# A change to a kernel

A Trainium2 kernel in Tile for eight cores. Each change is traced through the code before it is run; then its result is given, and at the end why.

## The inputs

From the reference program:

~~~python
D_MODEL = 1024
BATCH = 1
SEQ = 256
DEPTH = 1
ATT_HEAD_DIM = 64
ATT_HEADS = 8
ATT_GROUPS = ((128, 1), (512, 4), (2048, 16))
N_ATT_GROUPS = 3
ATT_QK_WIDTH = N_ATT_GROUPS * ATT_HEADS * ATT_HEAD_DIM
ATT_OUT_WIDTH = ATT_HEADS * ATT_HEAD_DIM
ATT_BLOCK = 128
NEG_INF = -1e30
HG_HEADS = 8
HG_EXPAND = 128
HG_WIDTH = HG_HEADS * HG_EXPAND
HG_HEAD_V = HG_WIDTH // HG_HEADS
HG_CHUNK = 32
RMS_EPS = 1e-6
SPLIT_SIZES = (ATT_QK_WIDTH,) * 3 + (HG_WIDTH,) * 4 + (D_MODEL,) * 2
N_IN = 3 * ATT_QK_WIDTH + 4 * HG_WIDTH + 2 * D_MODEL
N_EXPERTS = 64
TOP_K = 8
N_EXPERT_GROUPS = 8
TOPK_GROUPS = 4
EXPERT_FF = 256
SHARED_FF = 256
ROUTED_SCALE = 2.5
MOE_BLOCK = 512
PLE_DIM = 256
LN_EPS = 1e-5
DEEPNORM_ALPHA = (2.0 * DEPTH) ** 0.25
DEEPNORM_BETA = (8.0 * DEPTH) ** -0.25
kernel_name = 'hybrid_dilated_attn_hgrn2_moe_block'
~~~

The reference program's inputs, by name, type and shape, before any split over the cores:

~~~text
x: bfloat16 [1, 256, 1024]
p: bfloat16 [1, 1, 256, 256]
w_in: bfloat16 [1, 1024, 10752]
hgrn_lb_logits: bfloat16 [2, 1024]
hgrn_norm_w: bfloat16 [1, 1024]
w_branch_att: bfloat16 [1, 512, 1024]
w_branch_hgrn: bfloat16 [1, 1024, 1024]
w_out: bfloat16 [1, 1024, 1024]
ln1_w: bfloat16 [1, 1024]
ln1_b: bfloat16 [1, 1024]
router_w: bfloat16 [1, 1024, 64]
router_bias: bfloat16 [1, 64]
expert_w_gate: bfloat16 [1, 64, 1024, 256]
expert_w_up: bfloat16 [1, 64, 1024, 256]
expert_w_down: bfloat16 [1, 64, 256, 1024]
shared_w_gate: bfloat16 [1, 1024, 256]
shared_w_up: bfloat16 [1, 1024, 256]
shared_w_down: bfloat16 [1, 256, 1024]
ple_gate_w: bfloat16 [1, 1024, 1024]
ple_proj_w: bfloat16 [1, 256, 1024]
ln2_w: bfloat16 [1, 1024]
ln2_b: bfloat16 [1, 1024]
~~~

## The kernel

This version passes the check below. Parts that the changes do not touch are left out, as marked.

~~~python
import ml_dtypes
import numpy as np
import concourse.bass as bass
from concourse import mybir
AX = ("core_a", "core_b", "hbm")
BF = mybir.dt.bfloat16
F32 = mybir.dt.float32
OP = mybir.AluOpType
AF = mybir.ActivationFunctionType
GROUP = [list(range(8))]
ALPHA = 2.0 ** 0.25
CAP = 64
# ... lines 13 to 29 left out
def _bias_tables():
    q = np.arange(128)[:, None]
    k = np.arange(128)[None, :]
    tab = np.zeros((8, 128, 3, 2, 128), np.float32)
# ... lines 34 to 41 left out
def _consts():
    p = np.arange(128)
    parts = {}
    parts["ident"] = np.eye(128)
    parts["amask"] = ((p[:, None] // 32 == p[None, :] // 32) & (p[:, None] <= p[None, :])).astype(np.float32)
    parts["bmask"] = (p[:, None] // 32 == np.arange(4)[None, :]).astype(np.float32)
    rst = np.ones((128, 256))
# ... lines 49 to 51 left out
    parts["selw"] = (np.arange(135)[None, :] - 7 == 8 * (p[:, None] % 16)).astype(np.float32)
    parts["iota"] = np.broadcast_to(np.arange(1, CAP + 1)[None, :], (128, CAP))
    offs = {}
    o = 0
    for n, v in parts.items():
# ... lines 57 to 60 left out
def kernel(tc, ins, outs):
    nc = tc.nc
    pid = nc.sync.partition_id()
    pid_g = nc.gpsimd.partition_id()
    pid_v = nc.vector.partition_id()
    cnp, coff = _consts()
    c_dram = nc.inline_tensor(cnp)
    b_dram = nc.inline_tensor(_bias_tables().astype(ml_dtypes.bfloat16))
    p_ = np.arange(128)
    g4_dram = nc.inline_tensor(((p_[:, None] // 4 == p_[None, :] // 4) / 1024.0).astype(np.float32))
    ET = mybir.EngineType
    SYNC = mybir.DependencyInfo(mybir.DependencyClass.Sync, mybir.DependencyReason.DATA)
# ... lines 73 to 82 stand in the diff
            return pool.tile(list(shape), dt, name=name, tag=TAGS.get(name, name))
        def ps():
            return pp.tile([128, 512], F32, name="ps", tag="ps")
        def pc():
            return pp.tile([128, 512], F32, name="pc", tag="pc")
        act, dve, pe, pool_e, sync = nc.scalar, nc.vector, nc.tensor, nc.gpsimd, nc.sync
        AXX = mybir.AxisListType.X
        nc.scalar.preload_act_table_set("natural_log_exp_and_others")
        cst = sb("cst", [128, cnp.shape[1]])
        act.dma_start(out=cst[:], in_=c_dram[:, :])
        def C(n):
# ... lines 94 to 101 stand in the diff
            return i
        x_sb = sb("x_sb", [128, 2, 1024])
        xd = ins["x"][0]
        xr = xd.rearrange("(t p) d -> p t d", p=128)
        load(x_sb[:, 0], xr[:, 0], 0)
        load(x_sb[:, 1], xr[:, 1], 0)
        lbl = sb("lbl", [128, 2])
        gain = sb("gain", [128, 1])
        act.dma_start(out=lbl[:], in_=ins["hgrn_lb_logits"].rearrange("o c -> c o"))
        act.dma_start(out=gain[:], in_=ins["hgrn_norm_w"].rearrange("o c -> c o"))
        g4 = sb("g4", [128, 128], F32)
        act.dma_start(out=g4[:], in_=g4_dram[:, :])
        win = ins["w_in"][0].rearrange("(k p) c -> p k c", p=128)
        w_fq = sb("w_fq", [128, 2, 8, 128])
        w_ig = sb("w_ig", [128, 2, 8, 128])
        w_gg = sb("w_gg", [128, 2, 8, 128])
        wst = {"f": w_fq[:, 0], "qh": w_fq[:, 1], "i": w_ig[:, 0], "g": w_ig[:, 1], "ga": w_gg[:, 0], "gh": w_gg[:, 1]}
        for n, base in (("f", 5632), ("qh", 4608), ("i", 6656), ("g", 7680)):
            load(wst[n], win[:, :, bass.ds(pid * 128 + base, 128)], 4)
        wqkv = sb("wqkv", [128, 8, 9, 64])
        order = [(0, 0), (0, 1), (1, 0), (1, 1), (0, 2), (1, 2), (2, 0), (2, 1), (2, 2)]
        for j, (typ, g) in enumerate(order):
            load(wqkv[:, :, j, :], win[:, :, bass.ds(pid * 64 + typ * 1536 + g * 512, 64)], 4)
            if j == 5:
                atb = sb("atb", [128, 1920])
                btab = atb[:, 0:768]
                P1 = atb[:, 768:1536]
                P0 = atb[:, 1536:1920]
                load(btab, b_dram[bass.ds(pid, 1), :, :].rearrange("o p c -> p (o c)"), 4)
        for n, base in (("ga", 8704), ("gh", 9728)):
            load(wst[n], win[:, :, bass.ds(pid * 128 + base, 128)])
# ... lines 133 to 187 stand in the diff
        pool_e.memset(plf[:], 0.0)
        def sig(out, in_, shape, name):
            t = pool.tile(list(shape), F32, name=name, tag="sgtmp", bufs=3)
            a = t[:]
            act.activation(a, in_, AF.Exp, scale=-1.0)
# ... lines 193 to 198 stand in the diff
            for kk in range(2):
                for t in range(2):
                    pe.matmul(t_[:, kk * 256 + t * 128: kk * 256 + (t + 1) * 128],
                              x_sb[:, t, (2 * k2 + kk) * 128:(2 * k2 + kk + 1) * 128], ident, start=True, stop=True)
            dst = xT[:, 2 * k2:2 * k2 + 2, :].rearrange("p k t -> p (k t)")
            if k2 % 2:
                act.copy(dst, t_[:])
            else:
                dve.tensor_copy(dst, t_[:])
        def stat(wfn, t_):
            for k in range(8):
                pe.matmul(t_[:, 0:256], wfn(k), xT[:, k, :], start=k == 0, stop=k == 7)
            return t_
# ... lines 212 to 216 left out
        sig(lb[:], lbd[:], [128, 1], "lbt")
        dve.tensor_scalar(oml[:], lb[:], -1.0, 1.0, OP.mult, OP.add)
# ... lines 219 to 221 left out
        pf = stat(lambda k: wst["f"][:, k, :], ps())
        sf = sb("sf", [128, 256], F32)
        sig(sf[:], pf[:, 0:256], [128, 256], "sft")
        lnf = sb("lnf", [128, 256], F32)
        act.activation(lnf[:], sf[:], AF.Ln, bias=lb[:, 0:1], scale=oml[:, 0:1])
        key = sb("key", [128, 256], F32)
        dve.tensor_scalar(key[:], sf[:], noml[:, 0:1], oml[:, 0:1], OP.mult, OP.add)
        bcum = sb("bcum", [128, 256], F32)
        dve.tensor_tensor_scan(out=bcum[:], data0=C("rst"), data1=lnf[:], initial=0.0, op0=OP.mult, op1=OP.add)
        eb = sb("eb", [128, 256], F32)
        enb = sb("enb", [128, 256], F32)
        act.activation(enb[:], bcum[:], AF.Exp, scale=-1.0)
        act.activation(eb[:], bcum[:], AF.Exp)
        pq = stat(lambda k: wst["qh"][:, k, :], ps())
        ki = sb("ki", [128, 256])
        dve.tensor_tensor(out=ki[:], in0=key[:], in1=enb[:], op=OP.mult)
        qd = sb("qd", [128, 256])
        dve.tensor_tensor(out=qd[:], in0=pq[:, 0:256], in1=eb[:], op=OP.mult)
        ke = sb("ke", [128, 256])
        dve.tensor_tensor(out=ke[:].rearrange("p (c j) -> p c j", j=32), in0=ki[:].rearrange("p (c j) -> p c j", j=32),
                          in1=eb[:].rearrange("p (c j) -> p c j", j=32)[:, :, 31:32].broadcast_to([128, 8, 32]), op=OP.mult)
        pi = ps()
        for t in range(2):
            for k in range(8):
                pe.matmul(pi[:, t * 128:(t + 1) * 128], xT[:, k, t * 128:(t + 1) * 128], wst["i"][:, k, :], start=k == 0, stop=k == 7)
        si = sb("si", [128, 256], F32)
# ... lines 248 to 285 stand in the diff
                dve.tensor_copy(St[:, 1, :], kv)
            else:
                dve.scalar_tensor_tensor(out=St[:, c + 1, :], in0=St[:, c, :], scalar=eb[:, 32 * c + 31:32 * c + 32], in1=kv, op0=OP.mult, op1=OP.add)
            o_ = 32 * ((c + 1) % 4)
            pe.matmul(pO[(c + 1) // 4][:, o_:o_ + 32], St[:, c + 1, :], qd[:, 32 * c + 32:32 * c + 64], start=False, stop=True, skip_group_check=True)
        def half_a(t):
            hs_ = slice(t * 128, (t + 1) * 128)
            act.activation(sq[:, hs_], pO[t][:, 0:128], AF.Square)
            dve.tensor_tensor(out=og[:, hs_], in0=pO[t][:, 0:128], in1=gs[:, hs_], op=OP.mult)
        def half_b(t, pM):
            hs_ = slice(t * 128, (t + 1) * 128)
# ... lines 297 to 339 stand in the diff
                pe.matmul(pv[:, t * 192:(t + 1) * 192], xT[:, k, t * 128:(t + 1) * 128], wqkv[:, k, 6:9, :].rearrange("p g c -> p (g c)"),
                          start=k == 0, stop=k == 7)
        mx = sb("mx", [128, 4], F32)
        nm = sb("nm", [128, 2], F32)
        den = sb("den", [128, 4], F32)
# ... lines 345 to 356 stand in the diff
        dve.tensor_scalar(dg[:, 1, :], ident, den[:, 1:2], None, OP.mult)
# ... lines 358 to 363 stand in the diff
                if tri == 0:
                    src, dd = P0[:, j * 128:(j + 1) * 128], dg[:, 0, :]
                else:
                    jj = (tri - 1) * 3 + j
# ... lines 368 to 397 stand in the diff
            pe.matmul(pbh[:, 0:256], wh[:, k, :], yhg_all[:, k, :], start=k == 0, stop=k == 7)
        m1 = sb("m1", [128, 256], F32)
        dve.tensor_tensor(out=m1[:], in0=pbh[:, 0:256], in1=sgh[:], op=OP.mult)
        pba = ps()
        for k in range(4):
            pe.matmul(pba[:, 0:256], wa[:, k, :], yat_all[:, k, :], start=k == 0, stop=k == 3)
        m2 = sb("m2", [128, 256], F32)
        dve.tensor_tensor(out=m2[:], in0=pba[:, 0:256], in1=sga[:], op=OP.mult)
        mg = sb("mg", [128, 256])
        dve.tensor_tensor(out=mg[:], in0=m1[:], in1=m2[:], op=OP.add)
        pt1 = sb("pt1", [128, 2, 1024])
        for b in range(2):
            for n in range(2):
# ... lines 411 to 434 stand in the diff
            pre = sb(tag + "pre", [128, 256], F32)
            st = sb(tag + "st", [128, 2], F32)
# ... lines 437 to 442 stand in the diff
            dve.tensor_copy(ms[:], pst[:, 0:2])
            nv = sb(tag + "nv", [128, 1], F32)
            dve.scalar_tensor_tensor(out=nv[:], in0=ms[:, 0:1], scalar=ms[:, 0:1], in1=ms[:, 1:2], op0=OP.mult, op1=OP.subtract)
            rs = sb(tag + "rs", [128, 1], F32)
            act.activation(rs[:], nv[:], AF.Ln, scale=-1.0, bias=eps[:, 1:2])
# ... lines 448 to 453 stand in the diff
        pp_ = pc()
        for k in range(2):
            for t in range(2):
                pe.matmul(pp_[:, k * 256 + t * 128:k * 256 + (t + 1) * 128], p_sb[:, t, k * 128:(k + 1) * 128], ident, start=True, stop=True)
        act.copy(pT[:].rearrange("p k t -> p (k t)"), pp_[:])
        ppj = pc()
        for b in range(2):
            for k in range(2):
# ... lines 462 to 482 stand in the diff
            for k in range(8):
                pe.matmul(pl[:, b * 72:(b + 1) * 72], x1T4[:, 128 * b:128 * b + 128, k], rw9[:, k, :], start=k == 0, stop=k == 7)
        sc = sb("sc", [128, 2, 72], F32)
        sig(sc[:].rearrange("p b e -> p (b e)"), pl[:, 0:144], [128, 144], "sct")
        for b in range(2):
            for n in range(2):
                t_ = pc()
# ... lines 490 to 507 stand in the diff
        def tt(name, shape, a, b, op):
            t_ = sb(name, shape, F32)
            dve.tensor_tensor(out=t_[:], in0=a, in1=b, op=op)
            return t_
        h1 = tt("h1", [128, 18, 4], s8[:, :, 0:4], s8[:, :, 4:8], OP.max)
        l1 = tt("l1", [128, 18, 4], s8[:, :, 0:4], s8[:, :, 4:8], OP.min)
        h2 = tt("h2", [128, 18, 2], h1[:, :, 0:2], h1[:, :, 2:4], OP.max)
        a2 = tt("a2", [128, 18, 2], h1[:, :, 0:2], h1[:, :, 2:4], OP.min)
        b2 = tt("b2", [128, 18, 2], l1[:, :, 0:2], l1[:, :, 2:4], OP.max)
        l2 = tt("l2", [128, 18, 2], a2[:], b2[:], OP.max)
        h3 = tt("h3", [128, 18, 1], h2[:, :, 0:1], h2[:, :, 1:2], OP.max)
        a3 = tt("a3", [128, 18, 1], h2[:, :, 0:1], h2[:, :, 1:2], OP.min)
        b3 = tt("b3", [128, 18, 1], l2[:, :, 0:1], l2[:, :, 1:2], OP.max)
        l3 = tt("l3", [128, 18, 1], a3[:], b3[:], OP.max)
        gsc = tt("gsc", [128, 2, 9], h3[:].rearrange("p (b g) o -> p b (g o)", b=2), l3[:].rearrange("p (b g) o -> p b (g o)", b=2), OP.add)
# ... lines 523 to 525 left out
        gm = tt("gm", [128, 2, 9], gsc[:], top[:, :, 3:4].broadcast_to([128, 2, 9]), OP.is_ge)
        pen = sb("pen", [128, 18], F32)
        dve.tensor_scalar(pen[:], gm[:].rearrange("p b g -> p (b g)"), 1.0, 1e30, OP.subtract, OP.mult)
        selm = tt("selm", [128, 18, 8], s8, pen[:].rearrange("p (g o) -> p g o", o=1).broadcast_to([128, 18, 8]), OP.add)
# ... lines 530 to 534 left out
        dve.tensor_tensor(out=ml[:], in0=selm2[:, :, 64:72], in1=top8[:, :, 7:8].broadcast_to([128, 2, 8]), op=OP.is_ge)
        mk = tt("mk", [128, 2, 72], selm2, top8[:, :, 7:8].broadcast_to([128, 2, 72]), OP.is_ge)
        ppos = ps()
        pe.matmul(ppos[:, 0:8], C("upper"), ml[:, 0, :], start=True, stop=True)
        pe.matmul(ppos[:, 8:16], ones[:], ml[:, 0, :], start=True, stop=False)
        pe.matmul(ppos[:, 8:16], C("upper"), ml[:, 1, :], start=False, stop=True)
        posm = sb("posm", [128, 16])
        dve.scalar_tensor_tensor(out=posm[:], in0=ppos[:, 0:16], scalar=1.0, in1=ml[:].rearrange("p b e -> p (b e)"), op0=OP.add, op1=OP.mult)
        Pm = sb("Pm", [128, 2, 8 * CAP])
        Pm3 = Pm[:].rearrange("p b (e s) -> p (b e) s", e=8)
# ... lines 545 to 574 stand in the diff
            t_ = ps()
            for i in range(2):
                e = 2 * pr + i
                for j in range(4):
# ... lines 579 to 585 stand in the diff
            sig(hsg[:], gv, [128, 2, 128], f"hsgt{pr}")
            dve.tensor_tensor(out=hsg[:], in0=gv, in1=hsg[:], op=OP.mult)
            hT = sb(f"hT{pr}", [128, 2, 128])
            dve.tensor_tensor(out=hT[:], in0=uv, in1=hsg[:], op=OP.mult)
            hTs[pr] = hT
        def down(pr):
            hT = hTs[pr]
            for n in range(2):
                py = ps()
                for f in range(2):
                    for i in range(2):
                        pe.matmul(py[64 * i:64 * i + 64, :], hT[:, i, f * 64:(f + 1) * 64], wed[2 * pr + i][:, f, n * 512:(n + 1) * 512],
                                  start=f == 0, stop=f == 1, skip_group_check=True)
                if n:
# ... lines 600 to 644 stand in the diff
        with tc.collective(replica_groups=GROUP, shared_outs=[yall[:]], sems=1) as cc:
            inc = cc.remote_dma_broadcast_einops(yall[:], yo[:], remote_sem=cc.sems[0], repeat="R p f -> S p R f")
            cc.wait_inc(cc.sems[0], inc, acquire=[yall[:]])
        od = outs[0][0].rearrange("(s t) (q c) -> (t q) s c", s=8, q=4)
        sync.dma_start(out=od, in_=yall[:])
~~~

## The check

Each version is built for the chip and then run in the instruction-level simulator with its race detector on. The run must end, and the outputs must be finite and agree with the reference within bounds. A version can fail by a data race, a semaphore race, a deadlock, NaN or inf, wrong values, a read of memory that it has not written, or a refusal by the build. The simulator fills memory that was never written with NaN and refuses most reads of bytes that still belong to an earlier tile. Tile gives a tile its slot at its first write; tiles of one tag take their slots in the order in which the code first writes them, while other ready work may be reordered; a deadlock over slots is found when the kernel is built. The race detector takes semaphore waits and drains, with what follows from them, as order. Queue order serves between TensorE's matmuls and transposes, except in the row-tile case below; on another engine it does not order a compute instruction's write after an earlier compute instruction's read, whatever the distance. It also counts as data races, when nothing orders them, two engines on one PSUM bank and 32-partition quadrant, reads included; two matmuls from different row tiles of one tiling mode into one bank and quadrant; and two Pool instructions in which different Q7 cores both read or both write the same 16 partitions, the cores being counted from each operand's start partition. A wait on an engine's compute instruction covers its earlier compute instructions. Most reads of SBUF or PSUM bytes last written under another tensor's name are refused, padding included.

## Change 1, to the kernel above

~~~diff
--- before.py
+++ after.py
@@ -73,10 +73,10 @@
     with tc.sbuf_pool(name="sb", bufs=1) as pool, tc.psum_pool(name="ps", bufs=4) as pp, \
             tc.manual_schedule(engines={ET.PE, ET.Activation, ET.DVE, ET.SP, ET.Pool}):
         TAGS = {}
-        for tag, names in {"U1": "wqkv Y", "T0": "x_sb rcv1 x1tok yall", "U2": "xT x1Ta", "T2": "yhg_all pt2", "T3": "yat_all rcv2",
+        for tag, names in {"U1": "wqkv Y", "T0": "x_sb rcv1 x1tok yall", "U2": "xT x1Ta", "T2": "yhg_all xT2", "T3": "yat_all",
                            "F0": "sf hsg0", "F1": "lnf hsg1", "F2": "key hsg2", "F3": "bcum hsg3", "F4": "enb l1pre", "F5": "si l1junk",
                            "F6": "sg l2pre", "F7": "og l2junk", "F8": "rr plg", "F9": "m1 shs", "G0": "Vm Pm", "G1": "St Pg", "G2": "PT PgT",
-                           "W4": "w_fq wd4", "W5": "w_ig wd5", "W6": "w_gg wd6", "W7": "wah wd7", "W3": "atb wd3"}.items():
+                           "W4": "w_fq wd4", "W5": "w_ig wd5", "W6": "w_gg wd6", "W7": "wah wd7", "W3": "atb wd3", "Q0": "wo pt20", "Q1": "St2 pt21", "Q2": "eb rcv20", "Q3": "pt1 rcv21"}.items():
             for n in names.split():
                 TAGS[n] = tag
         def sb(name, shape, dt=BF):
@@ -94,8 +94,10 @@
             o, w = coff[n]
             return cst[:, o:o + w]
         issued = []
-        def load(dst, src, depth=3):
+        def load(dst, src, depth=3, gate=None):
             i = sync.dma_start(out=dst, in_=src)
+            if gate is not None:
+                tc.add_manual_dep(i.ins, gate.ins.name, SYNC)
             if depth and len(issued) >= depth:
                 tc.add_manual_dep(i.ins, issued[-depth].ins.name, SYNC)
             issued.append(i)
@@ -133,55 +135,25 @@
         wah = sb("wah", [128, 2, 8, 128])
         wa = wah[:, 0, 0:4]
         wh = wah[:, 1]
-        load(wh, ins["w_branch_hgrn"][0].rearrange("(p k) c -> p k c", p=128))
-        load(wa, ins["w_branch_att"][0].rearrange("(p k) c -> p k c", p=128))
-        wo = sb("wo", [128, 1024])
-        load(wo[:], ins["w_out"][0])
-        x_own = sb("x_own", [128, 256])
-        load(x_own[:], xd[bass.ds(pid * 32, 32), :].rearrange("t (q c) -> (t q) c", q=4), 4)
-        lnp = {}
-        for n in ("ln1_w", "ln1_b"):
-            lnp[n] = sb(n, [128, 256])
+        load(wa, ins["w_branch_att"][0].rearrange("(p k) c -> p k c", p=128), 4)
+        load(wh, ins["w_branch_hgrn"][0].rearrange("(p k) c -> p k c", p=128), 4)
+        weg, weu, wed = [], [], []
+        def load_e(lst, nm, e, **kw):
+            t = sb(f"{nm}{e}", [128, 8, 256])
+            load(t[:], ins[nm][0, e].rearrange("(k p) c -> p k c", p=128), **kw)
+            lst.append(t)
+        def bcast_rows(n):
             h = ins[n].rearrange("o (q c) -> (o q) c", q=4)
-            load(lnp[n][:], bass.AP(tensor=h.tensor, offset=h.offset, ap=[[0, 32], [256, 4], [1, 256]]), 5)
-        rw = sb("rw", [128, 8, 64])
-        load(rw[:], ins["router_w"][0].rearrange("(k p) c -> p k c", p=128), 6)
-        rb = sb("rb", [128, 64])
-        h = ins["router_bias"]
-        load(rb[:], bass.AP(tensor=h[0].tensor, offset=h[0].offset, ap=[[0, 128], [1, 64]]), 5)
-        p_sb = sb("p_sb", [128, 2, 256])
-        load(p_sb[:], ins["p"][0, 0].rearrange("(t p) d -> p t d", p=128), 5)
-        wpp = sb("wpp", [128, 2, 128])
-        load(wpp[:], ins["ple_proj_w"][0].rearrange("(k p) c -> p k c", p=128), 5)
-        weg, weu, wed = [], [], []
-        def load_gu(e):
-            for lst, nm in ((weg, "expert_w_gate"), (weu, "expert_w_up")):
-                t = sb(f"{nm}{e}", [128, 8, 256])
-                load(t[:], ins[nm][0, e].rearrange("(k p) c -> p k c", p=128))
-                lst.append(t)
-        for e in range(4):
-            load_gu(e)
-        wpg = sb("wpg", [128, 8, 128])
-        load(wpg[:], ins["ple_gate_w"][0].rearrange("(k p) c -> p k c", p=128))
-        wsg = sb("wsg", [128, 8, 32])
-        load(wsg[:], ins["shared_w_gate"][0].rearrange("(k p) c -> p k c", p=128))
-        wsu = sb("wsu", [128, 8, 32])
-        load(wsu[:], ins["shared_w_up"][0].rearrange("(k p) c -> p k c", p=128))
-        wsd = sb("wsd", [32, 1024])
-        load(wsd[:], ins["shared_w_down"][0])
-        for n in ("ln2_w", "ln2_b"):
-            lnp[n] = sb(n, [128, 256])
-            h = ins[n].rearrange("o (q c) -> (o q) c", q=4)
-            load(lnp[n][:], bass.AP(tensor=h.tensor, offset=h.offset, ap=[[0, 32], [256, 4], [1, 256]]))
-        for e in range(4, 8):
-            load_gu(e)
+            return bass.AP(tensor=h.tensor, offset=h.offset, ap=[[0, 32], [256, 4], [1, 256]])
         eps = sb("eps", [128, 2], F32)
+        ones = sb("ones", [128, 128])
+        dve.memset(ones[:], 1.0)
+        wrm = sb("wrm", [128, 512])
+        dve.memset(wrm[:], 0.0)
         dve.memset(eps[:, 0:1], 1e-6)
         dve.memset(eps[:, 1:2], 1e-5)
         mean128 = sb("mean128", [128, 128])
         dve.memset(mean128[:], 1.0 / 128)
-        ones = sb("ones", [128, 128])
-        dve.memset(ones[:], 1.0)
         rb9 = sb("rb9", [128, 72], F32)
         rw9 = sb("rw9", [128, 8, 72])
         plf = sb("plf", [128, 2, 1024])
@@ -193,6 +165,11 @@
             act.activation(a, a, AF.Ln, bias=1.0)
             act.activation(out, a, AF.Exp, scale=-1.0)
         ident = C("ident")
+        def warm(n, bank):
+            t_ = bank()
+            for _ in range(n):
+                pe.matmul(t_[:], ones[:], wrm[:], start=True, stop=True)
+        warm(6, pc)
         xT = sb("xT", [128, 8, 256])
         for k2 in range(4):
             t_ = ps()
@@ -248,38 +225,47 @@
         sig(si[:], pi[:, 0:256], [128, 256], "sit")
         V = sb("V", [128, 2, 128])
         dve.tensor_tensor(out=V[:].rearrange("p t v -> p (t v)"), in0=pi[:, 0:256], in1=si[:], op=OP.mult)
+        pg = stat(lambda k: wst["g"][:, k, :], ps())
         pA = ps()
         for t in range(2):
             pe.matmul(pA[:, t * 128:(t + 1) * 128], ki[:, t * 128:(t + 1) * 128], qd[:, t * 128:(t + 1) * 128], start=True, stop=True)
+        p01 = stat(lambda k: wqkv[:, k, 0:2, :].rearrange("p g c -> p (g c)"), pc())
         pK = pc()
         for t in range(2):
             pe.matmul(pK[:, t * 128:(t + 1) * 128], ke[:, t * 128:(t + 1) * 128], ident, start=True, stop=True)
         keT = sb("keT", [128, 256])
         act.copy(keT[:], pK[:, 0:256])
+        q01 = sb("q01", [128, 256])
+        act.activation(q01[:], p01[:, 0:256], AF.Copy, scale=0.125)
         Vm = sb("Vm", [128, 2, 4, 128])
-        for t in range(2):
-            dve.tensor_tensor(out=Vm[:, t], in0=V[:, t:t + 1, :].broadcast_to([128, 4, 128]),
+        def make_vm(eng, t):
+            eng.tensor_tensor(out=Vm[:, t], in0=V[:, t:t + 1, :].broadcast_to([128, 4, 128]),
                               in1=C("bmask").rearrange("p (j o) -> p j o", o=1).broadcast_to([128, 4, 128]), op=OP.mult)
+        make_vm(dve, 0)
+        make_vm(pool_e, 1)
         AT = sb("AT", [128, 2, 128])
         dve.tensor_tensor(out=AT[:], in0=pA[:, 0:256].rearrange("p (t c) -> p t c", t=2),
                           in1=C("amask").rearrange("p (o c) -> p o c", o=1).broadcast_to([128, 2, 128]), op=OP.mult)
-        pg = stat(lambda k: wst["g"][:, k, :], ps())
+        pk01 = stat(lambda k: wqkv[:, k, 2:4, :].rearrange("p g c -> p (g c)"), pc())
         sg = sb("sg", [128, 256], F32)
         sig(sg[:], pg[:, 0:256], [128, 256], "sgt")
+        k01 = sb("k01", [128, 256])
+        act.copy(k01[:], pk01[:, 0:256])
         St = sb("St", [128, 8, 128])
-        pKVs = []
-        for t in range(2):
-            pKV = pc()
-            pe.matmul(pKV[:], keT[:, t * 128:(t + 1) * 128], Vm[:, t].rearrange("p j v -> p (j v)"), start=True, stop=True)
-            pKVs.append(pKV)
-        pO = [ps(), ps()]
-        for t in range(2):
-            pe.matmul(pO[t][:, 0:128], V[:, t, :], AT[:, t, :], start=True, stop=False, skip_group_check=True)
         yhg = sb("yhg", [128, 256])
         sq = sb("sq", [128, 256])
         og = sb("og", [128, 256], F32)
         rr = sb("rr", [128, 256], F32)
         gs = sb("gs", [128, 256], F32)
+        pKVs = []
+        pO = []
+        for t in range(2):
+            pKV = pc()
+            pe.matmul(pKV[:], keT[:, t * 128:(t + 1) * 128], Vm[:, t].rearrange("p j v -> p (j v)"), start=True, stop=True)
+            pKVs.append(pKV)
+            pOt = ps()
+            pe.matmul(pOt[:, 0:128], V[:, t, :], AT[:, t, :], start=True, stop=False, skip_group_check=True)
+            pO.append(pOt)
         def state(c):
             kv = pKVs[c // 4][:, (c % 4) * 128:(c % 4 + 1) * 128]
             if c == 0:
@@ -297,43 +283,40 @@
             pe.matmul(pM[:, 0:128], mean128[:], sq[:, hs_], start=True, stop=True)
             act.activation(rr[:, hs_], pM[:, 0:128], AF.Ln, bias=eps[:, 0:1])
             act.activation(rr[:, hs_], rr[:, hs_], AF.Exp, scale=-0.5)
+        def half_c(t):
+            hs_ = slice(t * 128, (t + 1) * 128)
             dve.tensor_tensor(out=yhg[:, hs_], in0=og[:, hs_], in1=rr[:, hs_], op=OP.mult)
-        qT = sb("qT", [64, 3, 256])
-        kT = sb("kT", [64, 3, 256])
         for c in range(4):
             state(c)
         dve.scalar_tensor_tensor(out=gs[:], in0=pg[:, 0:256], scalar=gainf[:, 0:1], in1=sg[:], op0=OP.mult, op1=OP.mult)
+        qk2 = stat(lambda k: wqkv[:, k, 4:6, :].rearrange("p g c -> p (g c)"), pc())
+        q2 = sb("q2", [64, 256])
+        k2 = sb("k2", [64, 256])
+        act.activation(q2[:], qk2[0:64, 0:256], AF.Copy, scale=0.125)
+        act.copy(k2[:], qk2[64:128, 0:256])
         half_a(0)
-        p01 = stat(lambda k: wqkv[:, k, 0:2, :].rearrange("p g c -> p (g c)"), pc())
         for c in range(4, 7):
             state(c)
+        bt3 = btab.rearrange("p (g c) -> p g c", g=3)
+        s1a = ps()
+        s1b = pc()
+        s0 = pc()
+        def bias(dst, tab):
+            pe.matmul(dst, ident, tab, start=True, stop=False, skip_group_check=True)
+        def score(dst, q, k):
+            pe.matmul(dst, q, k, start=False, stop=True, skip_group_check=True)
+        bias(s1a[:].rearrange("p (g c) -> p g c", g=2), bt3[:, 0::2, :])
+        score(s1a[:, 0:256], q01[0:64, 128:256], k01[0:64, :])
+        bias(s1b[:, 0:256], bt3[:, 1, :])
+        score(s1b[:, 0:256], q01[64:128, 128:256], k01[64:128, :])
+        score(s1a[:, 256:512], q2[:, 128:256], k2[:])
+        bias(s0[:, 0:384].rearrange("p (g c) -> p g c", g=3), bt3[:, :, 128:256])
+        score(s0[:, 0:128], q01[0:64, 0:128], k01[0:64, 0:128])
+        score(s0[:, 256:384], q2[:, 0:128], k2[:, 0:128])
+        score(s0[:, 128:256], q01[64:128, 0:128], k01[64:128, 0:128])
         half_b(0, ps())
         half_a(1)
-        half_b(1, ps())
-        act.activation(qT[:, 1, :], p01[64:128, 0:256], AF.Copy, scale=0.125)
-        dve.tensor_scalar(qT[:, 0, :], p01[0:64, 0:256], 0.125, None, OP.mult)
-        yhg_all = sb("yhg_all", [128, 8, 256])
-        with tc.collective(replica_groups=GROUP, shared_outs=[yhg_all[:]], sems=1) as cc:
-            inc = cc.remote_dma_broadcast_einops(yhg_all[:], yhg[:], remote_sem=cc.sems[0], repeat="R (a k) f -> S (R a) k f", sizes={"R": 8, "a": 16, "k": 8})
-            cc.wait_inc(cc.sems[0], inc, acquire=[yhg_all[:]])
-        k01 = stat(lambda k: wqkv[:, k, 2:4, :].rearrange("p g c -> p (g c)"), ps())
-        dve.tensor_copy(kT[:, 0, :], k01[0:64, 0:256])
-        act.copy(kT[:, 1, :], k01[64:128, 0:256])
-        qk2 = stat(lambda k: wqkv[:, k, 4:6, :].rearrange("p g c -> p (g c)"), pc())
-        dve.tensor_scalar(qT[:, 2, :], qk2[0:64, 0:256], 0.125, None, OP.mult)
-        act.copy(kT[:, 2, :], qk2[64:128, 0:256])
-        bt3 = btab.rearrange("p (g c) -> p g c", g=3)
-        s1a = ps()
-        s1b = ps()
-        s0 = ps()
-        pe.matmul(s1a[:], ident, btab[:, 0:512], start=True, stop=False, skip_group_check=True)
-        for g in range(2):
-            pe.matmul(s1a[:, g * 256:(g + 1) * 256], qT[:, g, 128:256], kT[:, g, :], start=False, stop=True, skip_group_check=True)
-        pe.matmul(s0[:, 0:384].rearrange("p (g c) -> p g c", g=3), ident, bt3[:, :, 128:256], start=True, stop=False, skip_group_check=True)
-        pe.matmul(s1b[:, 0:256], ident, btab[:, 512:768], start=True, stop=False, skip_group_check=True)
-        pe.matmul(s1b[:, 0:256], qT[:, 2, 128:256], kT[:, 2, :], start=False, stop=True, skip_group_check=True)
-        for g in range(3):
-            pe.matmul(s0[:, g * 128:(g + 1) * 128], qT[:, g, 0:128], kT[:, g, 0:128], start=False, stop=True, skip_group_check=True)
+        half_c(0)
         pv = pc()
         for t in range(2):
             for k in range(8):
@@ -345,12 +328,18 @@
         dg = sb("dg", [128, 2, 128])
         PT = sb("PT", [128, 9, 128])
         vt = sb("vt", [128, 2, 192])
+        dve.tensor_reduce(out=mx[:, 1:2], in_=s1b[:, 0:256], axis=AXX, op=OP.max)
         dve.tensor_reduce(out=mx[:, 0:1], in_=s1a[:], axis=AXX, op=OP.max)
-        dve.tensor_reduce(out=mx[:, 1:2], in_=s1b[:, 0:256], axis=AXX, op=OP.max)
         dve.tensor_reduce(out=nm[:, 1:2], in_=mx[:, 0:2], axis=AXX, op=OP.max, negate=True)
         act.activation(P1[:, 0:512], s1a[:], AF.Exp, bias=nm[:, 1:2], accum_out=den[:, 1:2])
         act.activation(P1[:, 512:768], s1b[:, 0:256], AF.Exp, bias=nm[:, 1:2], accum_out=den[:, 2:3])
         dve.tensor_reduce(out=nm[:, 0:1], in_=s0[:, 0:384], axis=AXX, op=OP.max, negate=True)
+        half_b(1, ps())
+        half_c(1)
+        yhg_all = sb("yhg_all", [128, 8, 256])
+        with tc.collective(replica_groups=GROUP, shared_outs=[yhg_all[:]], sems=1) as cc:
+            inc = cc.remote_dma_broadcast_einops(yhg_all[:], yhg[:], remote_sem=cc.sems[0], repeat="R (a k) f -> S (R a) k f", sizes={"R": 8, "a": 16, "k": 8})
+            cc.wait_inc(cc.sems[0], inc, acquire=[yhg_all[:]])
         act.activation(P0, s0[:, 0:384], AF.Exp, bias=nm[:, 0:1], accum_out=den[:, 0:1])
         dve.tensor_tensor(out=den[:, 1:2], in0=den[:, 1:2], in1=den[:, 2:3], op=OP.add)
         dve.reciprocal(den[:, 1:2], den[:, 1:2])
@@ -358,6 +347,9 @@
         dve.tensor_copy(vt[:].rearrange("p t c -> p (t c)"), pv[:, 0:384])
         dve.reciprocal(den[:, 0:1], den[:, 0:1])
         dve.tensor_scalar(dg[:, 0, :], ident, den[:, 0:1], None, OP.mult)
+        sga = sb("sga", [128, 256], F32)
+        sgh = sb("sgh", [128, 256], F32)
+        pga = stat(lambda k: wst["ga"][:, k, :], ps())
         for tri in (1, 2, 0):
             pt = pc()
             for j in range(3):
@@ -368,30 +360,46 @@
                     src, dd = P1[:, jj * 128:(jj + 1) * 128], dg[:, 1, :]
                 pe.matmul(pt[:, j * 128:(j + 1) * 128], src, dd, start=True, stop=True)
             dst = PT[:, tri * 3:tri * 3 + 3, :].rearrange("p a b -> p (a b)")
-            if tri == 1:
+            if tri != 2:
                 act.copy(dst, pt[:, 0:384])
             else:
                 dve.tensor_copy(dst, pt[:, 0:384])
-        pY = ps()
+        pgh = stat(lambda k: wst["gh"][:, k, :], ps())
+        pY = pc()
         for j in range(6):
-            pe.matmul(pY[0:64, 128:256], vt[:, j % 2, (j // 2) * 64:(j // 2 + 1) * 64], PT[:, 3 + j, :], start=j == 0, stop=j == 5)
+            g = (0, 2, 1)[j // 2]
+            pe.matmul(pY[0:64, 128:256], vt[:, j % 2, g * 64:(g + 1) * 64], PT[:, 3 + j, :], start=j == 0, stop=j == 5)
         for g in range(3):
             pe.matmul(pY[0:64, 0:128], vt[:, 0, g * 64:(g + 1) * 64], PT[:, g, :], start=g == 0, stop=g == 2)
         yat = sb("yat", [64, 256])
-        act.copy(yat[:], pY[0:64, 0:256])
+        dve.tensor_copy(yat[:, 128:256], pY[0:64, 128:256])
+        g_yat = dve.tensor_copy(yat[:, 0:128], pY[0:64, 0:128])
         yat_all = sb("yat_all", [128, 4, 256])
         with tc.collective(replica_groups=GROUP, shared_outs=[yat_all[:]], sems=1) as cc:
             inc = cc.remote_dma_broadcast_einops(yat_all[:], yat[:], remote_sem=cc.sems[0], repeat="R (a k) f -> S (R a) k f", sizes={"R": 8, "a": 16, "k": 4})
             cc.wait_inc(cc.sems[0], inc, acquire=[yat_all[:]])
+        wo = sb("wo", [128, 1024])
+        load(wo[:], ins["w_out"][0], gate=g_yat)
+        x_own = sb("x_own", [128, 256])
+        load(x_own[:], xd[bass.ds(pid * 32, 32), :].rearrange("t (q c) -> (t q) c", q=4))
+        lnp = {}
+        for n in ("ln1_w", "ln1_b"):
+            lnp[n] = sb(n, [128, 256])
+            load(lnp[n][:], bcast_rows(n), 4)
+        rw = sb("rw", [128, 8, 64])
+        load(rw[:], ins["router_w"][0].rearrange("(k p) c -> p k c", p=128), 5)
+        rb = sb("rb", [128, 64])
+        h = ins["router_bias"]
+        load(rb[:], bass.AP(tensor=h[0].tensor, offset=h[0].offset, ap=[[0, 128], [1, 64]]), 5)
+        p_sb = sb("p_sb", [128, 2, 256])
+        load(p_sb[:], ins["p"][0, 0].rearrange("(t p) d -> p t d", p=128), 5)
+        wpp = sb("wpp", [128, 2, 128])
+        load(wpp[:], ins["ple_proj_w"][0].rearrange("(k p) c -> p k c", p=128), 5)
         pool_e.tensor_copy(rw9[:, :, 0:64], rw[:])
         pool_e.tensor_copy(rw9[:, :, 64:72], rw[:, :, bass.ds(pid_g * 8, 8)])
         pool_e.tensor_copy(rb9[:, 0:64], rb[:])
         pool_e.tensor_copy(rb9[:, 64:72], rb[:, bass.ds(pid_g * 8, 8)])
-        sga = sb("sga", [128, 256], F32)
-        sgh = sb("sgh", [128, 256], F32)
-        pga = stat(lambda k: wst["ga"][:, k, :], ps())
         sig(sga[:], pga[:, 0:256], [128, 256], "sgat")
-        pgh = stat(lambda k: wst["gh"][:, k, :], ps())
         sig(sgh[:], pgh[:, 0:256], [128, 256], "sght")
         pbh = ps()
         for k in range(8):
@@ -411,24 +419,23 @@
                 t_ = pc()
                 pe.matmul(t_[:], mg[:, b::2], wo[:, n * 512:(n + 1) * 512], start=True, stop=True)
                 if n:
-                    act.copy(pt1[:, b, n * 512:(n + 1) * 512], t_[:])
+                    g_pt1 = act.copy(pt1[:, b, n * 512:(n + 1) * 512], t_[:])
                 else:
                     dve.tensor_copy(pt1[:, b, n * 512:(n + 1) * 512], t_[:])
-        for e in range(8):
-            t = sb(f"wd{e}", [128, 2, 1024])
-            load(t[:], ins["expert_w_down"][0, e].rearrange("(k p) c -> p k c", p=128))
-            wed.append(t)
+        load_e(weg, "expert_w_gate", 0, gate=g_pt1)
+        load_e(weu, "expert_w_up", 0)
+        load_e(weg, "expert_w_gate", 1)
         def a2a(src, dst):
             with tc.collective(replica_groups=GROUP, shared_outs=[dst], sems=1) as cc:
                 inc = cc.remote_dma_broadcast_einops(dst, src, remote_sem=cc.sems[0], rearrange="R (S a) b c -> S (R a) b c")
                 cc.wait_inc(cc.sems[0], inc, acquire=[dst])
-        def reduce_rows(rcv):
+        def reduce_rows(rcvq):
             t_ = ps()
             i = 0
-            for b in range(2):
-                for q in range(4):
+            for q in range(4):
+                for b in range(2):
                     o_ = 7 - 4 * b - q
-                    pe.matmul(t_[:, 0:256], C("selw")[:, o_:o_ + 128], rcv[:, b, q * 256:(q + 1) * 256], start=i == 0, stop=i == 7)
+                    pe.matmul(t_[:, 0:256], C("selw")[:, o_:o_ + 128], rcvq(b, q), start=i == 0, stop=i == 7)
                     i += 1
             return t_
         def layer_norm(res, addend, w, b, out, tag):
@@ -437,6 +444,7 @@
             dve.scalar_tensor_tensor(out=pre[:], in0=res, scalar=ALPHA, in1=addend, op0=OP.mult, op1=OP.add, accum_out=st[:, 0:1])
             junk = sb(tag + "junk", [128, 256], F32)
             act.activation(junk[:], pre[:], AF.Square, accum_out=st[:, 1:2])
+            warm(3, pc)
             pst = ps()
             pe.matmul(pst[:, 0:2], g4[:], st[:], start=True, stop=True)
             ms = sb(tag + "ms", [128, 2], F32)
@@ -448,6 +456,7 @@
             act.activation(rs[:], rs[:], AF.Exp, scale=-0.5)
             dve.scalar_tensor_tensor(out=pre[:], in0=pre[:], scalar=ms[:, 0:1], in1=w, op0=OP.subtract, op1=OP.mult)
             dve.scalar_tensor_tensor(out=out, in0=pre[:], scalar=rs[:, 0:1], in1=b, op0=OP.mult, op1=OP.add)
+            return pre, rs
         rcv1 = sb("rcv1", [128, 2, 1024])
         a2a(pt1[:], rcv1[:])
         pT = sb("pT", [128, 2, 256])
@@ -462,21 +471,44 @@
                 pe.matmul(ppj[:, b * 128:(b + 1) * 128], pT[:, k, b::2], wpp[:, k, :], start=k == 0, stop=k == 1)
         plp = sb("plp", [128, 2, 128], F32)
         act.copy(plp[:].rearrange("p t c -> p (t c)"), ppj[:, 0:256])
-        ps1 = reduce_rows(rcv1)
+        warm(6, pc)
+        ps1 = reduce_rows(lambda b, q: rcv1[:, b, q * 256:(q + 1) * 256])
         x1 = sb("x1", [128, 256], F32)
-        layer_norm(x_own[:], ps1[:, 0:256], lnp["ln1_w"][:], lnp["ln1_b"][:], x1[:], "l1")
         x1b = sb("x1b", [128, 256])
-        dve.tensor_copy(x1b[:], x1[:])
+        pre1, rs1 = layer_norm(x_own[:], ps1[:, 0:256], lnp["ln1_w"][:], lnp["ln1_b"][:], x1b[:], "l1")
+        warm(4, pc)
         px = ps()
         for j in range(2):
             pe.matmul(px[:, j * 128:(j + 1) * 128], x1b[:, j * 128:(j + 1) * 128], ident, start=True, stop=True)
         x1Tm = sb("x1Tm", [128, 256])
-        dve.tensor_copy(x1Tm[:].rearrange("p (m j) -> p j m", j=2), px[:, 0:256].rearrange("p (j m) -> p j m", j=2))
+        g_x1 = dve.tensor_copy(x1Tm[:].rearrange("p (m j) -> p j m", j=2), px[:, 0:256].rearrange("p (j m) -> p j m", j=2))
         x1Ta = sb("x1Ta", [128, 8, 256])
         x1tok = sb("x1tok", [128, 2, 1024])
         with tc.collective(replica_groups=GROUP, shared_outs=[x1Ta[:]], sems=1) as cc:
             inc = cc.remote_dma_broadcast_einops(x1Ta[:], x1Tm[:], remote_sem=cc.sems[0], repeat="R p f -> S p R f")
             cc.wait_inc(cc.sems[0], inc, acquire=[x1Ta[:]])
+        dve.scalar_tensor_tensor(out=x1[:], in0=pre1[:], scalar=rs1[:, 0:1], in1=lnp["ln1_b"][:], op0=OP.mult, op1=OP.add)
+        load_e(weu, "expert_w_up", 1, gate=g_x1)
+        wpg = sb("wpg", [128, 8, 128])
+        load(wpg[:], ins["ple_gate_w"][0].rearrange("(k p) c -> p k c", p=128))
+        for e in range(2, 8):
+            load_e(weg, "expert_w_gate", e)
+            load_e(weu, "expert_w_up", e)
+            if e == 4:
+                wsg = sb("wsg", [128, 8, 32])
+                load(wsg[:], ins["shared_w_gate"][0].rearrange("(k p) c -> p k c", p=128))
+                wsu = sb("wsu", [128, 8, 32])
+                load(wsu[:], ins["shared_w_up"][0].rearrange("(k p) c -> p k c", p=128))
+                wsd = sb("wsd", [32, 1024])
+                load(wsd[:], ins["shared_w_down"][0])
+                for n in ("ln2_w", "ln2_b"):
+                    lnp[n] = sb(n, [128, 256])
+                    load(lnp[n][:], bcast_rows(n))
+        for e in range(8):
+            t = sb(f"wd{e}", [128, 2, 1024])
+            load(t[:], ins["expert_w_down"][0, e].rearrange("(k p) c -> p k c", p=128))
+            wed.append(t)
+        warm(7, pc)
         x1T4 = x1Ta[:].rearrange("p r (t k) -> p (r t) k", k=8)
         pl = ps()
         for b in range(2):
@@ -490,18 +522,6 @@
                 for kk in range(4):
                     pe.matmul(t_[:, kk * 128:(kk + 1) * 128], x1T4[:, 128 * b:128 * b + 128, 4 * n + kk], ident, start=True, stop=True)
                 act.copy(x1tok[:, b, n * 512:(n + 1) * 512], t_[:])
-        psg = ps()
-        for j, w in enumerate((wsg, wsu)):
-            for k in range(8):
-                pe.matmul(psg[0:32, j * 256:(j + 1) * 256], w[:, k, :], x1T4[:, :, k], start=k == 0, stop=k == 7)
-        ppg = ps()
-        for b in range(2):
-            for k in range(8):
-                pe.matmul(ppg[:, b * 128:(b + 1) * 128], x1T4[:, b::2, k], wpg[:, k, :], start=k == 0, stop=k == 7)
-        shs = sb("shs", [32, 256], F32)
-        sig(shs[:], psg[0:32, 0:256], [32, 256], "shst")
-        plg = sb("plg", [128, 2, 128], F32)
-        sig(plg[:].rearrange("p b c -> p (b c)"), ppg[:, 0:256], [128, 256], "plgt")
         sel = sb("selt", [128, 2, 72], F32)
         dve.tensor_tensor(out=sel[:], in0=sc[:], in1=rb9[:].rearrange("p (o e) -> p o e", o=1).broadcast_to([128, 2, 72]), op=OP.add)
         s8 = sel[:].rearrange("p b (g e) -> p (b g) e", e=8)
@@ -545,30 +565,20 @@
         for b in range(2):
             dve.tensor_tensor(out=Pm3[:, 8 * b:8 * b + 8, :], in0=C("iota").rearrange("p (o s) -> p o s", o=1).broadcast_to([128, 8, CAP]),
                               in1=posm[:, 8 * b:8 * b + 8].rearrange("p (e o) -> p e o", o=1).broadcast_to([128, 8, CAP]), op=OP.is_equal)
-        xg = sb("xg", [128, 8, 8 * CAP])
-        for k in range(8):
-            t_ = ps()
-            for b in range(2):
-                pe.matmul(t_[:], x1tok[:, b, k * 128:(k + 1) * 128], Pm[:, b, :], start=b == 0, stop=b == 1)
-            if k % 2 == 0:
-                act.copy(xg[:, k, :], t_[:])
-            else:
-                dve.tensor_copy(xg[:, k, :], t_[:])
-        gt = tt("gt", [128, 2, 72], sc[:], mk[:], OP.mult)
-        gsum = sb("gsum", [128, 2], F32)
-        dve.tensor_reduce(out=gsum[:], in_=gt[:, :, 0:64], axis=AXX, op=OP.add)
-        dve.reciprocal(gsum[:], gsum[:])
-        gl = sb("gl", [128, 2, 8], F32)
-        dve.scalar_tensor_tensor(out=gl[:], in0=gt[:, :, 64:72], scalar=2.5, in1=gsum[:].rearrange("p (b o) -> p b o", o=1).broadcast_to([128, 2, 8]),
-                                 op0=OP.mult, op1=OP.mult)
-        Pg = sb("Pg", [128, 2, 8 * CAP])
-        Pg3 = Pg[:].rearrange("p b (e s) -> p (b e) s", e=8)
-        dve.tensor_tensor(out=Pg3, in0=Pm3, in1=gl[:].rearrange("p b (e o) -> p (b e) o", o=1).broadcast_to([128, 16, CAP]), op=OP.mult)
-        dve.tensor_tensor(out=plf[:, :, bass.ds(pid_v * 128, 128)], in0=plg[:], in1=plp[:], op=OP.mult)
-        hs = sb("hs", [32, 256])
-        dve.tensor_tensor(out=shs[:], in0=psg[0:32, 0:256], in1=shs[:], op=OP.mult)
-        dve.tensor_tensor(out=hs[:], in0=psg[0:32, 256:512], in1=shs[:], op=OP.mult)
         PgT = sb("PgT", [128, 4, 256])
+        xg = sb("xg", [128, 4, 8, 128])
+        def gather(pr):
+            for kh in range(2):
+                t_ = ps()
+                for kk in range(4):
+                    k = kh * 4 + kk
+                    for b in range(2):
+                        pe.matmul(t_[:, kk * 128:(kk + 1) * 128], x1tok[:, b, k * 128:(k + 1) * 128], Pm[:, b, pr * 128:(pr + 1) * 128], start=b == 0, stop=b == 1)
+                dst = xg[:, pr, kh * 4:kh * 4 + 4, :].rearrange("p k s -> p (k s)")
+                if kh == 0:
+                    act.copy(dst, t_[:])
+                else:
+                    dve.tensor_copy(dst, t_[:])
         Y = sb("Y", [128, 4, 1024])
         hTs = {}
         def gate_up(pr):
@@ -579,7 +589,7 @@
                     w = weg[e] if j < 2 else weu[e]
                     for k in range(8):
                         pe.matmul(t_[:, (i * 4 + j) * 64:(i * 4 + j + 1) * 64], w[:, k, (j % 2) * 128:(j % 2 + 1) * 128],
-                                  xg[:, k, e * CAP:(e + 1) * CAP], start=k == 0, stop=k == 7)
+                                  xg[:, pr, k, i * CAP:(i + 1) * CAP], start=k == 0, stop=k == 7)
             gv = t_[:].rearrange("p (e j) -> p e j", e=2)[:, :, 0:128]
             uv = t_[:].rearrange("p (e j) -> p e j", e=2)[:, :, 128:256]
             hsg = sb(f"hsg{pr}", [128, 2, 128], F32)
@@ -600,45 +610,72 @@
                     act.copy(Y[:, pr, n * 512:(n + 1) * 512], py[:])
                 else:
                     dve.tensor_copy(Y[:, pr, n * 512:(n + 1) * 512], py[:])
+        gather(0)
+        gather(1)
+        gt = tt("gt", [128, 2, 72], sc[:], mk[:], OP.mult)
+        gsum = sb("gsum", [128, 2], F32)
+        dve.tensor_reduce(out=gsum[:], in_=gt[:, :, 0:64], axis=AXX, op=OP.add)
+        dve.reciprocal(gsum[:], gsum[:])
+        gl = sb("gl", [128, 2, 8], F32)
+        dve.scalar_tensor_tensor(out=gl[:], in0=gt[:, :, 64:72], scalar=2.5, in1=gsum[:].rearrange("p (b o) -> p b o", o=1).broadcast_to([128, 2, 8]),
+                                 op0=OP.mult, op1=OP.mult)
+        Pg = sb("Pg", [128, 2, 8 * CAP])
+        Pg3 = Pg[:].rearrange("p b (e s) -> p (b e) s", e=8)
+        dve.tensor_tensor(out=Pg3, in0=Pm3, in1=gl[:].rearrange("p b (e o) -> p (b e) o", o=1).broadcast_to([128, 16, CAP]), op=OP.mult)
         gate_up(0)
+        gather(2)
+        gate_up(1)
+        gather(3)
+        gate_up(2)
         for h in range(2):
             t_ = ps()
             for c in range(2):
                 for b in range(2):
                     pe.matmul(t_[:, c * 256 + b * 128:c * 256 + (b + 1) * 128], Pg[:, b, (2 * h + c) * 128:(2 * h + c + 1) * 128], ident, start=True, stop=True)
             act.copy(PgT[:, 2 * h:2 * h + 2, :].rearrange("p c t -> p (c t)"), t_[:])
-        gate_up(1)
+        psg = ps()
+        for j, w in enumerate((wsg, wsu)):
+            for k in range(8):
+                pe.matmul(psg[0:32, j * 256:(j + 1) * 256], w[:, k, :], x1T4[:, :, k], start=k == 0, stop=k == 7)
+        ppg = ps()
+        for b in range(2):
+            for k in range(8):
+                pe.matmul(ppg[:, b * 128:(b + 1) * 128], x1T4[:, b::2, k], wpg[:, k, :], start=k == 0, stop=k == 7)
+        shs = sb("shs", [32, 256], F32)
+        sig(shs[:], psg[0:32, 0:256], [32, 256], "shst")
+        plg = sb("plg", [128, 2, 128], F32)
+        sig(plg[:].rearrange("p b c -> p (b c)"), ppg[:, 0:256], [128, 256], "plgt")
+        dve.tensor_tensor(out=plf[:, :, bass.ds(pid_v * 128, 128)], in0=plg[:], in1=plp[:], op=OP.mult)
+        hs = sb("hs", [32, 256])
+        dve.tensor_tensor(out=shs[:], in0=psg[0:32, 0:256], in1=shs[:], op=OP.mult)
+        dve.tensor_tensor(out=hs[:], in0=psg[0:32, 256:512], in1=shs[:], op=OP.mult)
+        gate_up(3)
         cm = [[pc() for _ in range(2)] for _ in range(2)]
         for b in range(2):
             for n in range(2):
                 nn = slice(n * 512, (n + 1) * 512)
                 pe.matmul(cm[b][n][:], ident, plf[:, b, nn], start=True, stop=False)
                 pe.matmul(cm[b][n][:], hs[:, b::2], wsd[:, nn], start=False, stop=False)
-        def combine(pr):
+        def combine(pr, n):
+            for b in range(2):
+                pe.matmul(cm[b][n][:], PgT[:, pr, b::2], Y[:, pr, n * 512:(n + 1) * 512], start=False, stop=pr == 3)
+        for pr in range(4):
+            down(pr)
+            if pr:
+                combine(pr - 1, 0)
+                combine(pr - 1, 1)
+        pt2 = [sb(f"pt2{n}", [128, 2, 512]) for n in range(2)]
+        rcv2 = [sb(f"rcv2{n}", [128, 2, 512]) for n in range(2)]
+        for n in range(2):
+            combine(3, n)
+            act.copy(pt2[n][:, 1, :], cm[1][n][:])
+            dve.tensor_copy(pt2[n][:, 0, :], cm[0][n][:])
+        with tc.collective(replica_groups=GROUP, shared_outs=[rcv2[0][:], rcv2[1][:]], sems=2) as cc:
+            incs = [cc.remote_dma_broadcast_einops(rcv2[n][:], pt2[n][:], remote_sem=cc.sems[n], rearrange="R (S a) b c -> S (R a) b c") for n in range(2)]
             for n in range(2):
-                for b in range(2):
-                    pe.matmul(cm[b][n][:], PgT[:, pr, b::2], Y[:, pr, n * 512:(n + 1) * 512], start=False, stop=pr == 3)
-        gate_up(2)
-        gate_up(3)
-        down(0)
-        down(1)
-        combine(0)
-        down(2)
-        combine(1)
-        down(3)
-        combine(2)
-        combine(3)
-        pt2 = sb("pt2", [128, 2, 1024])
-        for n in range(2):
-            for b in range(2):
-                nn = slice(n * 512, (n + 1) * 512)
-                if b:
-                    act.copy(pt2[:, b, nn], cm[b][n][:])
-                else:
-                    dve.tensor_copy(pt2[:, b, nn], cm[b][n][:])
-        rcv2 = sb("rcv2", [128, 2, 1024])
-        a2a(pt2[:], rcv2[:])
-        ps2 = reduce_rows(rcv2)
+                cc.wait_inc(cc.sems[n], incs[n], acquire=[rcv2[n][:]])
+        warm(8, ps)
+        ps2 = reduce_rows(lambda b, q: rcv2[q // 2][:, b, (q % 2) * 256:(q % 2) * 256 + 256])
         yo = sb("yo", [128, 256])
         layer_norm(x1[:], ps2[:, 0:256], lnp["ln2_w"][:], lnp["ln2_b"][:], yo[:], "l2")
         yall = sb("yall", [128, 8, 256])
~~~

### Trace

1. The diff, in order.
- `TAGS`: pt2 and rcv2 leave T2/T3; Q0 "wo pt20", Q1 "St2 pt21", Q2 "eb rcv20", Q3 "pt1 rcv21" are added.
- `load` gains `gate`, a Sync dependency on a compute instruction.
- The weight-load block shrinks; its loads move later. `ones` moves up and `wrm` is new.
- `warm(n, bank)` issues dummy matmuls into a "pc" or "ps" tile.
- HGRN: `pg`, `p01`, `pk01` move earlier; `q01`, `k01` [128,256] replace groups 0 and 1 of `qT`, `kT`; half of `Vm` goes to Pool.
- Attention scores: `q2`, `k2` [64,256], new layout of `s1a` and `s1b`, other operands and order of the scores in `s0`; `half_c` is split out.
- Softmax, PT copies, `pY` group order, `yat` copies; `pga`, `pgh` move earlier.
- Gated loads after `g_yat`, `g_pt1`, `g_x1`.
- Layer norm 1 writes `x1b`; `x1` is rebuilt later.
- MoE: `gather(pr)`, `xg` [128,4,8,128], reordered shared expert and gate.
- Second all-to-all split into halves with two semaphores.

2. Tags: does a new tile land on live bytes? `pt2{n}` and `rcv2{n}` yield pt20, pt21, rcv20, rcv21, matching the tag table. `eb` (256×4 = 1024 B) is last read in `state(6)` and in its last scan products; rcv20 (2048 B) comes much later, and the slot takes the larger size. `pt1` is last read by the first all-to-all, before rcv21. `wo` is last read by the pt1 matmuls, before pt20. Every order is old tile then new tile.

3. Moved loads: is anything read before it is written? `rw` and `rb` are loaded before the Pool copies to `rw9`, `rb9`; `p_sb`, `wpp` before `pT`; `wsg`, `wsu`, `wpg` before `psg`, `ppg`; `wed` before `down`. `ones` and `wrm` are memset before `warm(6, pc)`. The gates point at earlier compute (`g_yat`, `g_pt1`, `g_x1`) that waits on no later load, so the SP queue does not form a cycle there.

4. PSUM slots, four of "pc": warm, p01, pK, pk01, pKV0, pKV1, qk2, s1b, s0, pv, three pt, pY. pKV0 takes the warm slot; pKV1 takes pK's after `keT`; qk2 takes p01's after the `q01` activation; s1b takes pk01's after `k01`; s0 takes pKV0's, whose last reader is `state(3)`; pv takes qk2's, last read by the `k2` copy. All those readers stand before the new write. "ps": pf, pq, pi, pg, pA, pO0, pO1, s1a, pM0, pM1. s1a takes pA's slot after `AT`; pM0 needs pg's, released by `gs`, which is issued before `half_a(0)`. pM1 takes pO0's after `half_a(0)`. No new tile waits on a later instruction of its own engine.

5. Values of the new score layout. `s1a` holds groups 0 and 2 through `bt3[:, 0::2, :]`, `s1b` group 1, so P1 is g0, g2, g1; `g = (0, 2, 1)[j // 2]` indexes `vt` to match. `s0` is 0,1,2 and `PT[:, g]` uses 0,1,2. The scores agree with their bias columns.

6. Which array rows do the score matmuls use? `q01[0:64]` and `k01[0:64]` start at partition 0 with K=64; `q01[64:128]` and `k01[64:128]` start at 64, and the Trainium skill's TensorE page says the row position follows the operands' start partition. So there are two row tiles, 0 and 64, of one 64-row mode. The removed code kept all of `qT` and `kT` on partitions 0 to 63, one row tile only.

7. Does any bank receive both? `s1a`: `q01[0:64, 128:256]` and `q2`, both row tile 0. `s1b`: `q01[64:128, 128:256]`, row tile 64 alone. `s0`: `score(s0[:, 0:128], q01[0:64, 0:128], k01[0:64, 0:128])` and `score(s0[:, 256:384], q2[:, 0:128], k2[:, 0:128])` are row tile 0; then `score(s0[:, 128:256], q01[64:128, 0:128], k01[64:128, 0:128])` is row tile 64. `s0` is one [128,512] fp32 tile, 2 KiB, one bank. M is 128, so each of the three writes all four quadrants.

8. Is there an order between the second and third of these? They are neighbours on the TensorE queue, with no instruction of another engine between them. The third reads `q01` and `k01`, written long before and already waited for by earlier scores, so no new wait arises. Disjoint columns do not help: the hazard goes by bank and quadrant. The PSUM page of the Trainium skill says different row tiles cannot access one bank at once and that software must synchronise them; measured, they raise a collision or give silently wrong sums. Tile leaves two TensorE instructions with queue order only, and the check does not take queue order across row tiles. The bias matmul at K=128 is a different mode and lies before all three, so it does not separate them. This place stays open: a bank conflict, present on every schedule.

9. Remaining places. Vm on Pool: one Pool instruction with SBUF operands, V from DVE; legal, and Tile adds the wait. `k2` copy from partitions 64..127 to 0..63 on ScalarE has 64 partitions from 64, the same move as the removed `kT[:, 2, :]`. `x1b` is written from `pre1`, and `x1` afterwards from the same `pre1` and `rs1`, before its read in layer norm 2. `xg[:, pr, k, i*64:(i+1)*64]` matches `Pm` columns pr·128 + i·64 = e·64. The last tail: cm takes four pc slots, `combine(3, n)` closes each with `pr == 3`, and pt2 halves are copied before the sends; each receive half has its own semaphore and wait. `rcv2[q // 2]` with offset (q%2)·256 covers q = 0..3.

10. Weighing: slots, tags, values and semaphores close. The one remaining fault is step 8, met on the first trip through the score block on every core and schedule. The forecast is a data race reported on the bank of `s0`, ahead of any value comparison.

Verdict before the run: it fails with a data race (chance of passing: 8 in 100).

### Result

The version failed with a data race.

~~~text
concourse.bass_interp.WorkerRaceCondition: Worker process crashed during simulation: 1 (exit code 1), 2 (exit code 1), 3 (exit code 1), 4 (exit code 1), 5 (exit code 1), 6 (exit code 1), 7 (exit code 1), 8 (exit code 1)
Worker 1 raised bass_rust.PsumBankConflict: PSUM bank conflict (core 0): PE WRITE(pc_363) and the earlier PE WRITE(pc_363) both use PSUM bank 0, partitions 0-31, and nothing orders them: the earlier instruction is PE instruction #218 and engine PE is only synchronized with PE instructions through #196. PSUM collision: two Tensor Engine matmuls from different row tiles (stationary operands at SBUF partitions 0 and 64, tiling mode 64x128) write the same PSUM bank quadrant (partitions 0-127 and 0-127) without ordering. The PE array runs different row tiles of one tiling mode concurrently; on trn2 [cut]
Prior Instruction I-371 :  PE Matmult out=[dt.float32@pc_363_set+256:[[512, 128], [1, 128]]] in=[dt.bfloat16@k2_350_set:[[256, 64], [1, 128]], dt.bfloat16@q2_349_set:[[256, 64], [1, 128]]] start_tensor_calc=False stop_tensor_calc=True tile_size=(64, 128) tile_position=(0, 0) ldweights=False  layer=timed_kernel
Current Instruction I-372 :  PE Matmult out=[dt.float32@pc_363_set+128:[[512, 128], [1, 128]]] in=[dt.bfloat16@k01_315_set+16384:[[256, 64], [1, 128]], dt.bfloat16@q01_294_set+16384:[[256, 64], [1, 128]]] start_tensor_calc=False stop_tensor_calc=True tile_size=(64, 128) tile_position=(64, 0) ldweights=False  layer=timed_kernel
Prior Instruction Traceback:
File "kernel.py", line 315, in kernel
score(s0[:, 256:384], q2[:, 0:128], k2[:, 0:128])
File "kernel.py", line 307, in score
pe.matmul(dst, q, k, start=False, stop=True, skip_group_check=True)
~~~

## Trying a fix

Step 8 found this fault. The message names `pc_363`, the tile `s0`: I-371 (`q2`, `k2`, tile_position (0, 0)) at +256 and I-372 (`k01`, `q01`, tile_position (64, 0)) at +128, unordered because PE is synchronized only through #196 while the earlier write is #218. The repair must bring group 1 of `s0` to row tile 0.

~~~diff
--- before.py
+++ after.py
@@ -77,5 +77,5 @@
                            "F0": "sf hsg0", "F1": "lnf hsg1", "F2": "key hsg2", "F3": "bcum hsg3", "F4": "enb l1pre", "F5": "si l1junk",
                            "F6": "sg l2pre", "F7": "og l2junk", "F8": "rr plg", "F9": "m1 shs", "G0": "Vm Pm", "G1": "St Pg", "G2": "PT PgT",
-                           "W4": "w_fq wd4", "W5": "w_ig wd5", "W6": "w_gg wd6", "W7": "wah wd7", "W3": "atb wd3", "Q0": "wo pt20", "Q1": "St2 pt21", "Q2": "eb rcv20", "Q3": "pt1 rcv21"}.items():
+                           "W4": "w_fq wd4", "W5": "w_ig wd5", "W6": "w_gg wd6", "W7": "wah wd7", "W3": "atb wd3", "Q0": "wo pt20", "Q1": "St2 pt21", "Q2": "eb rcv20", "Q3": "pt1 rcv21", "Q4": "ke qk1"}.items():
             for n in names.split():
                 TAGS[n] = tag
@@ -295,4 +295,7 @@
         act.activation(q2[:], qk2[0:64, 0:256], AF.Copy, scale=0.125)
         act.copy(k2[:], qk2[64:128, 0:256])
+        qk1 = sb("qk1", [64, 2, 128])
+        dve.tensor_copy(qk1[:, 0, :], q01[64:128, 0:128])
+        dve.tensor_copy(qk1[:, 1, :], k01[64:128, 0:128])
         half_a(0)
         for c in range(4, 7):
@@ -314,5 +317,5 @@
         score(s0[:, 0:128], q01[0:64, 0:128], k01[0:64, 0:128])
         score(s0[:, 256:384], q2[:, 0:128], k2[:, 0:128])
-        score(s0[:, 128:256], q01[64:128, 0:128], k01[64:128, 0:128])
+        score(s0[:, 128:256], qk1[:, 0, :], qk1[:, 1, :])
         half_b(0, ps())
         half_a(1)
~~~

All three scores into `s0` now start at partition 0, so one row tile writes its bank, while `s1b` keeps row tile 64 alone. The values and column order stay the same. `qk1` needs 512 bytes per partition and takes the slot of `ke`, last read by the `pK` matmuls, so no space is added and the wait points backwards. The two copies precede `half_a(0)`. The remaining risk is a fault that the early stop hid in the reordered second half. Chance of passing: 77 in 100.

The patched version passed the check.

With `qk1` all K=64 scores into `s0` come from one row tile, and the pass bears out that the mixed row tiles were the fault; the patched version was not run on a chip. The "must" before the patch is too strong: keeping the two row tiles in different banks, or putting a real order between their writes, would also answer the message. The patch cures the fault. It gives up the row tile at partition 64 for the group-1 score of `s0` and adds two Vector copies; `s1b` keeps its packed operands. The printed lines show no second bank to mend. The shared tag `Q4` was not tested alone.

## Why change 1 failed

The deciding rule is in the check's text and the Trainium skill's PSUM page: matmuls from different row tiles of one tiling mode into one bank and quadrant need an order from software, which queue order is not. Before the change `qT` and `kT`, both [64, 3, 256], kept every score on partitions 0 to 63.

A run on the chip would go wrong too: the PSUM page reports error 1004 at four or more fp32 columns, and each write here has 128.

The trace in hindsight. The forecast was right. Steps 6 to 8 decided it.

Step 2 is false in "its last scan products": `eb` feeds `qd`, `ke` and the scalar in `state`, last in `state(6)`; the scan reads `C("rst")` and `lnf`.

Step 4's lists rest on left-out lines ahead of `pf`.

The failing run settles the `s0` bank. A deadlock over slots is found when the kernel is built, and this version reached the simulation, so that doubt is closed there too. The value doubts and any other deadlock are closed only by the pass of the patched version.

To carry over. When operands of matmuls with K of 64 or less are placed at different start partitions, list for each PSUM bank and quadrant the start partition and tiling mode of every such stationary operand whose product is written there. Two different starts of one tiling mode in one bank and quadrant need a real order between them, since TensorE queue order does not count across row tiles.
